# A change to a kernel

A Trainium2 kernel in Tile for eight cores. Each change is traced through the code before it is run; then its result is given, and at the end why.

## The inputs

From the reference program:

~~~python
D_MODEL = 2048
BATCH = 1
SEQ = 256
DEPTH = 1
MIX_WIDTH = D_MODEL
GROUP_WIDTH = MIX_WIDTH // 4
HEAD_DIM = 128
N_HEADS_PER_MIXER = GROUP_WIDTH // HEAD_DIM
CHUNK = 128
SHORT_CONV = 3
CONFORMER_CONV = 31
POOL_WINDOWS = (2, 4, 8, 16)
POOL_GROUP = GROUP_WIDTH // len(POOL_WINDOWS)
D_FF = ((8 * D_MODEL // 3 + 255) // 256) * 256
PLE_DIM = 256
EPS = 1e-6
A_COLS = 2 * GROUP_WIDTH
B_COLS = 3 * GROUP_WIDTH
C_COLS = 2 * GROUP_WIDTH
D_COLS = GROUP_WIDTH
IN_COLS = A_COLS + B_COLS + C_COLS + D_COLS
kernel_name = "hybrid_sgu_conv_conformer_pool_trunk"
_drawn_inputs = setup_float32
def setup_float32(seed: int = 0) -> dict:
    key = jax.random.key(0)
    ks = jax.random.split(key, 24)
    f = jnp.float32
    L, D, G, H, hd = DEPTH, D_MODEL, GROUP_WIDTH, N_HEADS_PER_MIXER, HEAD_DIM
    nrm = lambda k, shape, scale: jax.random.normal(k, shape, f) * scale
    gain = lambda k, shape: 1.0 + 0.05 * jax.random.normal(k, shape, f)
    return {
        "x": jax.random.normal(ks[0], (BATCH, SEQ, D), f),
        "p": jax.random.normal(ks[1], (DEPTH, BATCH, SEQ, PLE_DIM), f),
        "norm_mix_g": gain(ks[2], (L, D)),
        "w_in": nrm(ks[3], (L, D, IN_COLS), D ** -0.5),
        "sgu_ln_g": gain(ks[4], (L, H, hd)),
        "sgu_ln_b": nrm(ks[5], (L, H, hd), 0.02),
        "sgu_w": nrm(ks[6], (L, H, CHUNK, CHUNK), CHUNK ** -0.5),
        "sgu_b": gain(ks[7], (L, H, CHUNK)),
        "sc_conv_w": nrm(ks[8], (L, SHORT_CONV, G), SHORT_CONV ** -0.5),
        "cf_conv_w": nrm(ks[9], (L, CONFORMER_CONV, G), CONFORMER_CONV ** -0.5),
        "cf_conv_b": nrm(ks[10], (L, G), 0.02),
        "cf_ln_g": gain(ks[11], (L, G)),
        "cf_ln_b": nrm(ks[12], (L, G), 0.02),
        "pool_w": nrm(ks[13], (L, len(POOL_WINDOWS), POOL_GROUP, POOL_GROUP), POOL_GROUP ** -0.5),
        "pool_scale": 0.5 + 0.1 * jax.random.normal(ks[14], (L, G), f),
        "w_out": nrm(ks[15], (L, MIX_WIDTH, D), MIX_WIDTH ** -0.5),
        "norm_ffn_g": gain(ks[16], (L, D)),
        "w_gate": nrm(ks[17], (L, D, D_FF), D ** -0.5),
        "w_up": nrm(ks[18], (L, D, D_FF), D ** -0.5),
        "w_down": nrm(ks[19], (L, D_FF, D), D_FF ** -0.5),
        "norm_ple_g": gain(ks[20], (L, D)),
        "w_ple_gate": nrm(ks[21], (L, D, D), D ** -0.5),
        "w_ple_proj": nrm(ks[22], (L, PLE_DIM, D), PLE_DIM ** -0.5),
        "final_norm_g": gain(ks[23], (D,)),
    }
def setup_float32(seed=0):
    import zlib
    import numpy as np
    out = dict(_drawn_inputs(seed))
    spreads = {}
    factors = {'sgu_ln_g': 5.978,
     'sgu_ln_b': 28.433,
     'sgu_b': 4.227,
     'cf_conv_b': 5.047,
     'cf_ln_g': 3.636,
     'cf_ln_b': 8.0,
     'norm_ple_g': 34.316,
     'pool_scale': 3.359,
     'norm_ffn_g': 3.495}
    for name, (base, spread) in spreads.items():
        noise = np.random.default_rng([zlib.crc32(name.encode()), seed]).standard_normal(out[name].shape)
        drawn = base * np.exp(spread * noise) if base else spread * noise
        out[name] = __import__('jax').numpy.asarray(drawn.astype(out[name].dtype))
    for name, factor in factors.items():
        out[name] = (out[name] * factor).astype(out[name].dtype)
    return out
def setup_inputs():
    return {k: jnp.asarray(v).astype(jnp.bfloat16) for k, v in setup_float32(0).items()}
~~~

## The kernel

This version passes the check below.

~~~python
import concourse.bass as bass
from concourse import mybir
from concourse.masks import make_identity
ALL = ("core_a", "core_b", "hbm")
AB = ("core_a", "core_b")
BF = mybir.dt.bfloat16
F32 = mybir.dt.float32
ACT = mybir.ActivationFunctionType
ALU = mybir.AluOpType
ET = mybir.EngineType
EPS = 1e-6
D = 2048
SQD = float(D) ** 0.5
GROUPS = [list(range(8))]
def input_shard_spec():
    return {
        "w_in": (None, None, ALL),
        "w_out": (None, None, ALL),
        "w_gate": (None, None, ALL),
        "w_up": (None, None, ALL),
        "w_down": (None, ALL, None),
        "w_ple_gate": (None, None, ALL),
        "w_ple_proj": (None, None, ALL),
        "sgu_ln_g": (None, AB, None),
        "sgu_ln_b": (None, AB, None),
        "sgu_w": (None, AB, None, None),
        "sgu_b": (None, AB, None),
        "sc_conv_w": (None, None, AB),
        "cf_conv_w": (None, None, AB),
        "cf_conv_b": (None, AB),
        "cf_ln_g": (None, AB),
        "cf_ln_b": (None, AB),
        "pool_w": (None, AB, None, None),
        "pool_scale": (None, AB),
        "norm_ffn_g": (None, ALL),
        "norm_ple_g": (None, ALL),
        "final_norm_g": (ALL,),
    }
def kernel(tc, ins, outs):
    with tc.manual_schedule(engines={ET.PE, ET.Pool, ET.SP, ET.DVE, ET.Activation}):
        body(tc, ins, outs)
def body(tc, ins, outs):
    nc = tc.nc
    out = outs[0]
    SYNC = mybir.DependencyInfo(mybir.DependencyClass.Sync, mybir.DependencyReason.DATA)
    with tc.sbuf_pool(name="sb", bufs=1) as sb, tc.psum_pool(name="ps", bufs=1) as ps:
        def T(shape, dt, name, tag=None):
            return sb.tile(shape, dt, name=name, tag=tag or name)
        def big():
            return ps.tile([128, 512], F32, name="big", tag="big", bufs=4)
        def sm():
            return ps.tile([128, 512], F32, name="sm", tag="sm", bufs=4)
        zr = T([128, 8, 160], BF, "zr")
        cst = T([128, 8, 6], F32, "cst")
        obd = T([128, 8, 256], BF, "obd")
        oa = T([128, 8, 128], BF, "oa")
        o2 = T([128, 8, 128], BF, "o2")
        y10 = [T([128, 8, 128], BF, f"y10_{j}") for j in range(2)]
        y11 = T([128, 8, 256], BF, "y11")
        s1t = [T([128, 9, 1], F32, f"s1_{n}") for n in range(2)]
        pr0 = T([128, 8, 256], BF, "pr0")
        pr1 = [T([128, 8, 128], BF, f"pr1_{j}") for j in range(2)]
        y20 = T([128, 8, 256], BF, "y20")
        y21 = [T([128, 8, 128], BF, f"y21_{j}") for j in range(2)]
        s2t = [T([128, 9, 1], F32, f"s2_{n}") for n in range(2)]
        fo = [[T([128, 8, 128], BF, f"fo_{n}{j}") for j in range(2)] for n in range(2)]
        s3t = [T([128, 9, 2], F32, f"s3_{n}") for n in range(2)]
        s1, s2, s3 = ([t[:, 0:8] for t in ts] for ts in (s1t, s2t, s3t))
        shared = [zr, cst, obd, oa, o2, pr0, y20, y11] + y10 + s1 + pr1 + y21 + s2 + fo[0] + fo[1] + s3
        with tc.collective(replica_groups=GROUPS, shared_outs=[t[:] for t in shared], sems=24) as cc:
            sem_i = [0]
            def bcast(dst, src, **kw):
                s = cc.sems[sem_i[0]]
                sem_i[0] += 1
                inc = cc.remote_dma_broadcast_einops(dst[:], src, remote_sem=s, **kw)
                cc.wait_inc(s, inc, acquire=[dst[:]])
                return cc.last_trigger
            GATHER = "R p c -> S p R c"
            onesb = T([128, 128], BF, "onesb")
            nc.vector.memset(onesb[:], 1.0)
            ident = T([128, 128], BF, "ident")
            make_identity(nc, ident[:])
            wq = []
            def wload(dst, src, after=None, deep=None):
                i = nc.sync.dma_start(out=dst, in_=src)
                if deep and len(wq) >= deep:
                    tc.add_manual_dep(i.ins, wq[-deep].ins.name, SYNC, reason="pace")
                if after is not None:
                    tc.add_manual_dep(i.ins, after.ins.name, SYNC, reason="gate")
                wq.append(i)
            x = ins["x"][0]
            xs = T([128, 2, D], BF, "xs")
            gm = T([16, 128], BF, "gm")
            nc.scalar.dma_start(out=gm[:], in_=ins["norm_mix_g"][0].rearrange("(k p) -> k p", p=128))
            wload(xs[:, 0, :], x[0:128, :])
            w_in = T([128, 16, 512], BF, "w_in")
            win = ins["w_in"][0].rearrange("(k p) c -> p k c", p=128)
            for q in range(4):
                wload(w_in[:, 4 * q:4 * q + 4, :], win[:, 4 * q:4 * q + 4, :], deep=3)
                if q == 0:
                    wload(xs[:, 1, :], x[128:256, :])
            junk = T([128, D], BF, "junk")
            nc.scalar.activation(junk[:, 0:1], onesb[:, 0:1], ACT.Gelu_apprx_tanh)
            stk = T([34, 128], BF, "stk")
            stv = T([8, 128], BF, "stv")
            nc.scalar.dma_start(out=stk[0:31, :], in_=ins["cf_conv_w"][0])
            nc.scalar.dma_start(out=stk[31:34, :], in_=ins["sc_conv_w"][0])
            sguw = T([128, 128], BF, "sguw")
            nc.scalar.dma_start(out=sguw[:], in_=ins["sgu_w"][0, 0])
            poolw = T([128, 128], BF, "poolw")
            nc.scalar.dma_start(out=poolw[:], in_=ins["pool_w"][0, 0])
            def sload(dst, src):
                nc.gpsimd.dma_start(out=dst, in_=src)
            sload(stv[0:1, :], ins["sgu_ln_g"][0])
            sload(stv[1:2, :], ins["cf_ln_g"][:, :])
            sload(stv[2:3, :], ins["cf_ln_b"][:, :])
            sload(stv[3:4, :], ins["pool_scale"][:, :])
            sload(stv[4:6, :], ins["norm_ffn_g"][0].rearrange("(k p) -> k p", p=128))
            sload(stv[6:8, :], ins["norm_ple_g"][0].rearrange("(k p) -> k p", p=128))
            sgulb = T([1, 128], BF, "sgulb")
            sload(sgulb[:], ins["sgu_ln_b"][0])
            sgub = T([1, 128], BF, "sgub")
            sload(sgub[:], ins["sgu_b"][0])
            cfb = T([1, 128], BF, "cfb")
            sload(cfb[:], ins["cf_conv_b"][:, :])
            pid_sp = nc.sync.partition_id()
            xo = T([128, 2, 256], BF, "xo")
            wload(xo[:], x[:, bass.ds(pid_sp * 256, 256)].rearrange("(n p) c -> p n c", p=128))
            w_out = T([128, 16, 256], BF, "w_out")
            wo = ins["w_out"][0].rearrange("(k p) c -> p k c", p=128)
            pn = T([128, 2, 256], BF, "pn")
            wload(pn[:], ins["p"][0, 0].rearrange("(n p) c -> p n c", p=128))
            wproj = T([128, 2, 256], BF, "wproj")
            wload(wproj[:], ins["w_ple_proj"][0].rearrange("(k p) c -> p k c", p=128))
            for q in (3, 2, 1):
                wload(w_out[:, 4 * q:4 * q + 4, :], wo[:, 4 * q:4 * q + 4, :])
            wgu = {g: T([128, 16, 512], BF, f"wgu{g}") for g in range(3)}
            wg = ins["w_gate"][0].rearrange("(k p) c -> p k c", p=128)
            wu = ins["w_up"][0].rearrange("(k p) c -> p k c", p=128)
            ORDER = (2, 0, 1)
            later = [(w_out[:, 0:4, :], wo[:, 0:4, :])]
            for g in ORDER:
                cs = slice(448, 704) if g == 2 else slice(256 * g, 256 * g + 256)
                for w, off in ((wg, 0), (wu, 256)):
                    for q in range(4):
                        later.append((wgu[g][:, 4 * q:4 * q + 4, off:off + 256], w[:, 4 * q:4 * q + 4, cs]))
            wd = T([128, 6, D], BF, "wd")
            wdn = ins["w_down"][0]
            later.append((wd[0:64, 5, :], wdn[640:704, :]))
            for q in range(4):
                cs = slice(512 * q, 512 * q + 512)
                later.append((wd[:, 0:5, cs], wdn[0:640, cs].rearrange("(k p) c -> p k c", p=128)))
            late = T([128, 8192], BF, "late", "w_in")
            wple = late[:, 0:4096].rearrange("p (k c) -> p k c", k=16)
            parts_ = late[:, 4096:8192].rearrange("p (n s c) -> p n s c", n=2, s=8)
            wp = ins["w_ple_gate"][0].rearrange("(k p) c -> p k c", p=128)
            for q in range(2):
                later.append((wple[:, 8 * q:8 * q + 8, :], wp[:, 8 * q:8 * q + 8, :]))
            gfin = T([128, 256], BF, "gfin")
            later.append((gfin[:], ins["final_norm_g"][:].partition_broadcast(128)))
            def more(count, after=None, deep=None):
                for i in range(count):
                    if later:
                        wload(*later.pop(0), after=after if i == 0 else None, deep=deep)
            more(3)
            onesf = T([128, 128], F32, "onesf")
            nc.vector.memset(onesf[:], 1.0)
            for t in s1t + s2t + s3t:
                nc.vector.memset(t[:, 8:9, :], EPS * D / t.shape[2])
            mhalf = T([128, 2], F32, "mhalf")
            nc.vector.memset(mhalf[:], -0.5)
            tab = T([128, 8, 5], F32, "tab")
            nc.vector.memset(tab[:], 0.0)
            nc.vector.memset(tab[:, 1:8:2, 0:1], 1.0)
            nc.vector.memset(tab[:, 2:8, 1:2], 1.0)
            nc.vector.memset(tab[:, 4:8, 2:3], 1.0)
            nc.vector.memset(tab[:, 6:8, 3:4], 1.0)
            for h in range(4):
                nc.vector.memset(tab[:, 2 * h:2 * h + 2, 4:5], float(2 << h))
            def power(dst, src, n=1):
                nc.gpsimd.tensor_tensor(out=dst, in0=src, in1=mhalf[:, 0:n], op=ALU.pow)
            def rsqrt(dst, src, eps, n=1):
                nc.vector.tensor_scalar(dst, src, eps, None, op0=ALU.add)
                power(dst, dst, n)
            def rowcol(cols):
                for i, col in enumerate(cols):
                    nc.vector.tensor_scalar(dg[i][:], identf[:], col, SQD, op0=ALU.mult, op1=ALU.mult)
            def rowcast(dst, n=2):
                b = sm()
                for i in range(n):
                    nc.tensor.matmul(b[:, 128 * i:128 * i + 128], onesf[:], dg[i][:], start=True, stop=True)
                nc.vector.tensor_copy(dst, b[:, 0:128 * n])
            def warm(n):
                b = sm()
                for _ in range(n):
                    nc.tensor.matmul(b[:, 0:128], onesb[:], onesb[:], start=True, stop=True)
            warm(26)
            gp_ = sm()
            nc.tensor.matmul(gp_[:, 0:16], gm[:], ident[0:16, 0:16], start=True, stop=True)
            g_mix = T([128, 16], F32, "g_mix")
            nc.vector.tensor_copy(g_mix[:], gp_[:, 0:16])
            xT = T([128, 16, 256], BF, "xT")
            ssx = T([128, 2], F32, "ssx")
            rx = T([128, 2], F32, "rx")
            rxb = T([128, 256], F32, "rxb")
            dg = [T([128, 128], F32, f"dg{i}") for i in range(2)]
            identf = T([128, 128], F32, "identf")
            zp = [big() for _ in range(4)]
            def tpose(n, k4):
                tp = sm()
                for k in range(4):
                    kk = 4 * k4 + k
                    nc.tensor.matmul(tp[:, 128 * k:128 * k + 128], xs[:, n, 128 * kk:128 * kk + 128], ident[:], start=True, stop=True)
                ks = slice(4 * k4, 4 * k4 + 4)
                if k4 == 1:
                    for k in range(4):
                        kk = 4 * k4 + k
                        nc.scalar.activation(xT[:, kk, 128 * n:128 * n + 128], tp[:, 128 * k:128 * k + 128], ACT.Copy, scale=g_mix[:, kk:kk + 1])
                else:
                    nc.vector.tensor_tensor(out=xT[:, ks, 128 * n:128 * n + 128], in0=tp[:].rearrange("p (k t) -> p k t", k=4), in1=g_mix[:, ks].unsqueeze(2).to_broadcast([128, 4, 128]), op=ALU.mult)
            def zmm(k4, n0, n1):
                for c in range(4):
                    for k in range(4 * k4, 4 * k4 + 4):
                        nc.tensor.matmul(zp[c][:, 128 * n0:128 * n1], w_in[:, k, 128 * c:128 * c + 128], xT[:, k, 128 * n0:128 * n1], start=(k == 0 and n0 == 0), stop=(k == 15))
            zs = T([128, 8, 160], BF, "zs")
            diag = T([128, 34, 128], BF, "diag")
            vec = T([128, 8], F32, "vec")
            cvw = T([128, 34], F32, "cvw")
            wmT = T([128, 128], BF, "wmT")
            rw = T([1, 128], BF, "rw")
            bsgu = T([128, 128], F32, "bsgu")
            pos = T([128, 128], F32, "pos")
            nc.gpsimd.iota(pos[:], pattern=[[1, 128]], base=1, channel_multiplier=0, allow_small_or_imprecise_dtypes=True)
            nc.gpsimd.memset(zs[:, 0:8:2, 0:32], 0.0)
            nc.gpsimd.tensor_copy(identf[:], ident[:])
            def make_diag(eng, a, b):
                eng.tensor_tensor(out=diag[:, a:b, :], in0=ident[:].unsqueeze(1).to_broadcast([128, b - a, 128]), in1=cvw[:, a:b].unsqueeze(2).to_broadcast([128, b - a, 128]), op=ALU.mult)
            t0 = T([128, 1], F32, "t0")
            rcnt = T([128, 128], F32, "rcnt")
            for k4 in range(4):
                tpose(0, k4)
            nc.scalar.activation(junk[:], xs[:, 0, :], ACT.Square, accum_out=ssx[:, 0:1])
            warm(6)
            zmm(0, 0, 1)
            for k4 in range(4):
                tpose(1, k4)
            nc.scalar.activation(junk[:], xs[:, 1, :], ACT.Square, accum_out=ssx[:, 1:2])
            zmm(0, 1, 2)
            cv_ps = sm()
            nc.tensor.matmul(cv_ps[:, 0:34], stk[:], ident[0:34, 0:34], start=True, stop=True)
            nc.vector.tensor_scalar(cvw[:, 0:31], cv_ps[:, 0:31], 0.5, None, op0=ALU.mult)
            nc.vector.tensor_copy(cvw[:, 31:34], cv_ps[:, 31:34])
            make_diag(nc.gpsimd, 31, 34)
            make_diag(nc.vector, 0, 8)
            rsqrt(rx[:], ssx[:], EPS * D, 2)
            make_diag(nc.gpsimd, 14, 31)
            rowcol([rx[:, 0:1], rx[:, 1:2]])
            me = T([128, 5], F32, "me")
            pid_v = nc.vector.partition_id()
            nc.vector.tensor_copy(me[:], tab[:, bass.ds(pid_v, 1), :].rearrange("p a c -> p (a c)"))
            nc.vector.tensor_scalar(t0[:], me[:, 0:1], 128.0, None, op0=ALU.mult)
            nc.vector.tensor_scalar(rcnt[:], pos[:], t0[:, 0:1], me[:, 4:5], op0=ALU.add, op1=ALU.min)
            nc.vector.reciprocal(rcnt[:], rcnt[:])
            zmm(1, 0, 2)
            make_diag(nc.vector, 8, 14)
            rowcast(rxb[:])
            zmm(2, 0, 2)
            zmm(3, 0, 2)
            for c in range(4):
                nc.vector.tensor_tensor(out=zs[:, 2 * c + 1, 0:32], in0=zp[c][:, 96:128], in1=rxb[:, 96:128], op=ALU.mult)
                zi = nc.vector.tensor_tensor(out=zs[:, 2 * c:2 * c + 2, 32:160], in0=zp[c][:, 0:256].rearrange("p (n t) -> p n t", n=2), in1=rxb[:].rearrange("p (n t) -> p n t", n=2), op=ALU.mult)
            wt_ps = sm()
            nc.tensor.matmul(wt_ps[:, 0:128], sguw[:], ident[:], start=True, stop=True)
            nc.vector.tensor_copy(wmT[:], wt_ps[:, 0:128])
            bcast(zr, zs[:], rearrange="R p S t -> S p R t")
            more(5, after=zi)
            nc.gpsimd.affine_select(out=wmT[:], in_=wmT[:], pattern=[[1, 128]], compare_op=ALU.is_ge, fill=0.0, base=0, channel_multiplier=-1)
            vp = sm()
            nc.tensor.matmul(vp[:, 0:8], stv[:], ident[0:8, 0:8], start=True, stop=True)
            nc.scalar.activation(vec[:, 0:6], vp[:, 0:6], ACT.Copy)
            nc.scalar.activation(vec[:, 6:8], vp[:, 6:8], ACT.Copy, scale=0.5 * SQD)
            warm(6)
            rw_ps = sm()
            nc.tensor.matmul(rw_ps[0:1, 0:128], onesb[:, 0:1], wmT[:], start=True, stop=True)
            nc.scalar.activation(rw[:], rw_ps[0:1, 0:128], ACT.Copy)
            warm(6)
            bs_ps = sm()
            nc.tensor.matmul(bs_ps[:, 0:128], sgulb[:], rw[:], start=True, stop=False)
            nc.tensor.matmul(bs_ps[:, 0:128], onesb[0:1, :], sgub[:], start=False, stop=True)
            nc.scalar.activation(bsgu[:], bs_ps[:, 0:128], ACT.Copy)
            nc.gpsimd.memset(wd[64:128, 5, :], 0.0)
            latef = T([128, 8, 256], F32, "latef", "xT")
            h1 = [latef[:, n] for n in range(2)]
            pph = [latef[:, 2 + n] for n in range(2)]
            h2 = [latef[:, 4 + n] for n in range(2)]
            h3 = [latef[:, 6 + n] for n in range(2)]
            pT = T([128, 2, 256], BF, "pT")
            def p_transpose():
                for n in range(2):
                    tp = sm()
                    for k in range(2):
                        nc.tensor.matmul(tp[:, 128 * k:128 * k + 128], pn[:, n, 128 * k:128 * k + 128], ident[:], start=True, stop=True)
                    nc.scalar.activation(pT[:, :, 128 * n:128 * n + 128], tp[:, 0:256].rearrange("p (k t) -> p k t", k=2), ACT.Copy)
            def p_project():
                for n in range(2):
                    tp = sm()
                    for k in range(2):
                        nc.tensor.matmul(tp[:, 0:256], pT[:, k, 128 * n:128 * n + 128], wproj[:, k, :], start=(k == 0), stop=(k == 1))
                    nc.scalar.activation(pph[n], tp[:, 0:256], ACT.Copy, scale=0.5)
            p_transpose()
            warm(4)
            obds = T([128, 256], BF, "obds")
            oas = T([128, 128], BF, "oas")
            os2 = T([128, 128], BF, "os2")
            th = T([128, 160], F32, "th")
            nc.scalar.activation(th[:], zr[:, 6, :], ACT.Tanh, scale=0.5)
            guv = T([128, 2, 128], BF, "guv")
            nc.scalar.activation(guv[:, 1, :], zr[:, 1, 32:160], ACT.Gelu_apprx_tanh)
            nc.scalar.activation(guv[:, 0, :], zr[:, 0, 32:160], ACT.Gelu_apprx_tanh)
            hc = T([128, 160], BF, "hc")
            nc.vector.tensor_tensor(out=hc[:], in0=zr[:, 4, :], in1=zr[:, 2, :], op=ALU.mult)
            hh = T([128, 160], BF, "hh")
            nc.vector.scalar_tensor_tensor(out=hh[:], in0=th[:], scalar=1.0, in1=zr[:, 5, :], op0=ALU.add, op1=ALU.mult)
            nc.scalar.activation(junk[:, 0:1], onesb[:, 0:1], ACT.Silu)
            scp = sm()
            for j in range(3):
                nc.tensor.matmul(scp[:, 0:128], diag[:, 31 + j, :], hc[:, 30 + j:158 + j], start=(j == 0), stop=(j == 2))
            vt = sm()
            nc.tensor.matmul(vt[:, 0:128], guv[:, 1, :], ident[:], start=True, stop=True)
            cp = sm()
            def conv(a, b):
                for j in range(a, b):
                    nc.tensor.matmul(cp[:, 0:128], hh[:, 2 + j:130 + j], diag[:, j, :], start=(j == 0), stop=False)
            conv(0, 31)
            nc.tensor.matmul(cp[:, 0:128], onesb[0:1, :], cfb[:], start=False, stop=True)
            d = zr[:, 7, :]
            pa = T([128, 160], F32, "pa")
            pb = T([128, 160], F32, "pb")
            pc = T([128, 128], F32, "pc")
            pz = T([128, 128], BF, "pz")
            nc.gpsimd.tensor_tensor(out=pa[:, 1:160], in0=d[:, 1:160], in1=d[:, 0:159], op=ALU.add)
            vst6 = T([128, 6], F32, "vst6")
            vmv = T([128, 2], F32, "vmv")
            vr = T([128, 1], F32, "vr")
            nc.vector.scalar_tensor_tensor(out=pb[:, 3:160], in0=pa[:, 1:158], scalar=me[:, 1:2], in1=pa[:, 3:160], op0=ALU.mult, op1=ALU.add)
            nc.vector.bn_stats(out=vst6[:], in_=vt[:, 0:128])
            nc.vector.scalar_tensor_tensor(out=pa[:, 7:160], in0=pb[:, 3:156], scalar=me[:, 2:3], in1=pb[:, 7:160], op0=ALU.mult, op1=ALU.add)
            nc.vector.bn_aggr(out=vmv[:], in_=vst6[:])
            rsqrt(vr[:], vmv[:, 1:2], EPS)
            nc.vector.tensor_tensor(out=obds[:, 0:128], in0=scp[:, 0:128], in1=zr[:, 3, 32:160], op=ALU.mult)
            nc.vector.scalar_tensor_tensor(out=pb[:, 15:160], in0=pa[:, 7:152], scalar=me[:, 3:4], in1=pa[:, 15:160], op0=ALU.mult, op1=ALU.add)
            nc.vector.tensor_tensor(out=pc[:], in0=pb[:, 32:160], in1=rcnt[:], op=ALU.mult)
            nc.vector.tensor_tensor(out=pz[:], in0=pc[:], in1=d[:, 32:160], op=ALU.subtract)
            st6 = T([128, 6], F32, "st6")
            nc.vector.bn_stats(out=st6[:], in_=cp[:, 0:128])
            vh = T([128, 128], BF, "vh")
            nc.vector.tensor_scalar(vh[:], vt[:, 0:128], vmv[:, 0:1], vr[:, 0:1], op0=ALU.subtract, op1=ALU.mult)
            bcast(cst, st6[:], repeat=GATHER)
            pp = sm()
            nc.tensor.matmul(pp[:, 0:128], poolw[:], pz[:], start=True, stop=True)
            spp = sm()
            nc.tensor.matmul(spp[:, 0:128], vh[:], wmT[:], start=True, stop=True)
            nc.scalar.activation(obds[:, 128:256], pp[:, 0:128], ACT.Copy, scale=vec[:, 3:4])
            bcast(obd, obds[:], repeat=GATHER)
            sp2 = T([128, 128], F32, "sp2")
            nc.vector.scalar_tensor_tensor(out=sp2[:], in0=spp[:, 0:128], scalar=vec[:, 0:1], in1=bsgu[:], op0=ALU.mult, op1=ALU.add)
            nc.vector.tensor_tensor(out=oas[:], in0=sp2[:], in1=guv[:, 0, :], op=ALU.mult)
            bcast(oa, oas[:], repeat=GATHER)
            hps = [[big(), big()] for n in range(2)]
            def xadd(n):
                for j in range(2):
                    nc.tensor.matmul(hps[n][j][:, 0:128], xo[:, n, 128 * j:128 * j + 128], ident[:], start=True, stop=False)
            def omm(n, src, ks, base):
                for j in range(2):
                    for k in ks:
                        gi = base(k)
                        nc.tensor.matmul(hps[n][j][:, 0:128], w_out[:, k, 128 * j:128 * j + 128], src[:, 2 * (k % 4) + n, 128 * gi:128 * gi + 128], start=False, stop=(k == 11))
            BDK = (4, 5, 6, 7, 12, 13, 14, 15)
            for n in range(2):
                xadd(n)
            p_project()
            warm(22)
            cm = T([128, 2], F32, "cm")
            nc.vector.bn_aggr(out=cm[:], in_=cst[:].rearrange("p (h n) c -> p n h c", n=2)[:, bass.ds(pid_v % 2, 1)].rearrange("p n h c -> p (n h) c"))
            cr = T([128, 1], F32, "cr")
            rsqrt(cr[:], cm[:, 1:2], EPS)
            ch = T([128, 128], BF, "ch")
            nc.vector.tensor_scalar(ch[:], cp[:, 0:128], cm[:, 0:1], cr[:, 0:1], op0=ALU.subtract, op1=ALU.mult)
            chp = sm()
            nc.tensor.matmul(chp[:, 0:128], ch[:], ident[:], start=True, stop=True)
            gs = nc.scalar.activation(os2[:], chp[:, 0:128], ACT.Silu, scale=vec[:, 1:2], bias=vec[:, 2:3])
            bcast(o2, os2[:], repeat=GATHER)
            more(2, after=gs)
            def o_mm(n):
                omm(n, obd, BDK, lambda k: 0 if k < 8 else 1)
                omm(n, oa, range(4), lambda k: 0)
                omm(n, o2, range(8, 12), lambda k: 0)
            def sumsq(sq, name):
                sp_ = sm()
                for j in range(2):
                    nc.tensor.matmul(sp_[:, 0:1], sq[:, 128 * j:128 * j + 128], onesb[:, 0:1], start=(j == 0), stop=(j == 1))
                so = T([128, 1], F32, name)
                nc.vector.tensor_copy(so[:], sp_[:, 0:1])
                return so
            def total_r(parts, name):
                tot = T([128, 1], F32, name + "t")
                nc.vector.tensor_reduce(out=tot[:], in_=parts, axis=mybir.AxisListType.X, op=ALU.add)
                r = T([128, 1], F32, name + "r")
                power(r[:], tot[:])
                return r
            h1g = T([128, 2, 256], F32, "h1g")
            mid = T([128, 8, 256], BF, "mid", "xs")
            sqs = []
            for n in range(2):
                o_mm(n)
                y1s = mid[:, n]
                yi = nc.vector.tensor_scalar(y1s[:, 0:128], hps[n][0][:, 0:128], vec[:, 4:5], None, op0=ALU.mult)
                nc.scalar.activation(y1s[:, 128:256], hps[n][1][:, 0:128], ACT.Copy, scale=vec[:, 5:6])
                if n == 0:
                    for j in range(2):
                        bcast(y10[j], y1s[:, 128 * j:128 * j + 128], repeat=GATHER)
                    more(2, after=yi)
                else:
                    bcast(y11, y1s, repeat=GATHER)
                sq = mid[:, 2 + n]
                for j in range(2):
                    js = slice(128 * j, 128 * j + 128)
                    nc.scalar.activation(sq[:, js], hps[n][j][:, 0:128], ACT.Square)
                for j in range(2):
                    js = slice(128 * j, 128 * j + 128)
                    nc.vector.tensor_copy(h1[n][:, js], hps[n][j][:, 0:128])
                sqs.append(sq)
            for n in range(2):
                for j in range(2):
                    js = slice(128 * j, 128 * j + 128)
                    nc.vector.tensor_scalar(h1g[:, n, js], h1[n][:, js], vec[:, 6 + j:7 + j], None, op0=ALU.mult)
            def sums1():
                for n in range(2):
                    so = sumsq(sqs[n], f"as{n}")
                    t = bcast(s1[n], so[:], repeat=GATHER)
                more(100, after=t, deep=4)
            acts = [T([128, 6, 128], BF, f"act{n}") for n in range(2)]
            rb01 = T([128, 256], F32, "rb01")
            rbs = [rb01[:, 128 * n:128 * n + 128] for n in range(2)]
            for n in range(2):
                nc.gpsimd.memset(acts[n][64:128, 5, :], 0.0)
            nc.vector.tensor_copy(wgu[2][:, :, 256:320], wgu[2][:, :, 448:512])
            v2 = lambda ap: ap.rearrange("p (j t) -> p j t", j=2)
            pend = []
            def gate_up_mm(n, g):
                gp = big()
                w = wgu[g]
                if g < 2:
                    cols = [w[:, :, 128 * c:128 * c + 128] for c in range(4)]
                else:
                    cols = [w[:, :, c:c + 128] for c in (64, 192, 320)]
                cs_ = (0, 1, 2, 3) if g < 2 else (0, 2, 1)
                if n == 0 and g == ORDER[0]:
                    for j in range(2):
                        for c in cs_:
                            for r_ in range(8):
                                nc.tensor.matmul(gp[:, 128 * c:128 * c + 128], cols[c][:, 2 * r_ + j], y10[j][:, r_, :], start=(j == 0 and c == 0 and r_ == 0), stop=(j == 1 and r_ == 7 and c == cs_[-1]))
                        if j == 0:
                            sums1()
                    return gp
                for c in cs_:
                    if g == ORDER[0] and c == 2:
                        finish0()
                    for k in range(16):
                        src = y10[k % 2][:, k // 2, :] if n == 0 else y11[:, k // 2, 128 * (k % 2):128 * (k % 2) + 128]
                        nc.tensor.matmul(gp[:, 128 * c:128 * c + 128], cols[c][:, k], src, start=(k == 0), stop=(k == 15))
                return gp
            def gate_up_out(n, g, gp):
                act, rb = acts[n], rbs[n]
                rb2 = rb.unsqueeze(1).to_broadcast([128, 2, 128])
                t_ = sb.tile([128, 256], F32, name="fft", tag="fft", bufs=2)
                s_ = sb.tile([128, 256], F32, name="ffs", tag="ffs", bufs=2)
                u_ = sb.tile([128, 256], F32, name="ffu", tag="ffu", bufs=2)
                if g < 2:
                    nc.vector.tensor_tensor(out=v2(t_[:]), in0=v2(gp[:, 0:256]), in1=rb2, op=ALU.mult)
                    nc.scalar.activation(s_[:], t_[:], ACT.Silu)
                    nc.vector.tensor_tensor(out=v2(u_[:]), in0=v2(gp[:, 256:512]), in1=rb2, op=ALU.mult)
                    nc.vector.tensor_tensor(out=act[:, 2 * g:2 * g + 2, :], in0=v2(s_[:]), in1=v2(u_[:]), op=ALU.mult)
                else:
                    nc.scalar.activation(u_[0:64, 128:256], gp[64:128, 128:256], ACT.Copy)
                    nc.vector.tensor_tensor(out=t_[:, 0:128], in0=gp[:, 0:128], in1=rb, op=ALU.mult)
                    nc.vector.tensor_tensor(out=t_[0:64, 128:256], in0=gp[0:64, 128:256], in1=rb[0:64, :], op=ALU.mult)
                    nc.scalar.activation(s_[:, 0:128], t_[:, 0:128], ACT.Silu)
                    nc.scalar.activation(s_[0:64, 128:256], t_[0:64, 128:256], ACT.Silu)
                    nc.vector.tensor_tensor(out=u_[:, 0:128], in0=gp[:, 256:384], in1=rb, op=ALU.mult)
                    nc.vector.tensor_tensor(out=u_[0:64, 128:256], in0=u_[0:64, 128:256], in1=rb[0:64, :], op=ALU.mult)
                    nc.vector.tensor_tensor(out=act[:, 4, :], in0=s_[:, 0:128], in1=u_[:, 0:128], op=ALU.mult)
                    nc.vector.tensor_tensor(out=act[0:64, 5, :], in0=s_[0:64, 128:256], in1=u_[0:64, 128:256], op=ALU.mult)
            def finish0():
                tot = T([128, 2], F32, "ftot")
                for i in range(2):
                    nc.vector.tensor_reduce(out=tot[:, i:i + 1], in_=s1t[i][:, :, 0], axis=mybir.AxisListType.X, op=ALU.add)
                rf = T([128, 2], F32, "rf")
                power(rf[:], tot[:], 2)
                rowcol([rf[:, 0:1], rf[:, 1:2]])
                rowcast(rb01[:])
                gate_up_out(0, ORDER[0], pend[0])
            def gate_up(n, g):
                gp = gate_up_mm(n, g)
                if n == 0 and g == ORDER[0]:
                    pend.append(gp)
                else:
                    gate_up_out(n, g, gp)
            def down(n, cts, eng):
                dp = big()
                for c, ct in enumerate(cts):
                    for i, k in enumerate((4, 5, 0, 1, 2, 3)):
                        nc.tensor.matmul(dp[:, 128 * c:128 * c + 128], wd[:, k, 128 * ct:128 * ct + 128], acts[n][:, k, :], start=(i == 0), stop=(i == 5))
                return dp
            def evac(dst, src, i):
                if i % 2 == 0:
                    nc.vector.tensor_copy(dst, src)
                else:
                    nc.scalar.activation(dst, src, ACT.Copy)
            def down0():
                part = parts_[:, 0]
                for q in range(4):
                    dp = down(0, range(4 * q, 4 * q + 4), q)
                    evac(part[:, 2 * q:2 * q + 2, :].rearrange("p a b -> p (a b)"), dp[:], q)
                bcast(pr0, part, rearrange="R p S c -> S p R c")
            def down1(j, mid_=None):
                part = parts_[:, 1].rearrange("p s (j t) -> p j s t", j=2)[:, j]
                for q, (a, b) in enumerate(((0, 4), (4, 8)) if j == 0 else ((0, 4), (4, 6), (6, 8))):
                    dp = down(1, [2 * s + j for s in range(a, b)], q)
                    evac(part[:, a:b, :], dp[:, 0:128 * (b - a)].rearrange("p (s t) -> p s t", s=b - a), q + j)
                    if q == 0 and mid_:
                        mid_()
                bcast(pr1[j], part, rearrange="R p S c -> S p R c")
            plef = T([128, 8, 256], F32, "plef", "w_out")
            pts, phs = [[plef[:, 2 * i + n] for n in range(2)] for i in range(2)]
            hsum, gfs = plef[:, 4], plef[:, 5]
            y2s = [mid[:, 4 + n] for n in range(2)]
            sq2 = [mid[:, 6 + n] for n in range(2)]
            def fold(n, j):
                js = slice(128 * j, 128 * j + 128)
                if n == 0:
                    hs = hsum[:, js]
                    nc.vector.tensor_reduce(out=hs, in_=pr0[:, :, js].rearrange("p r c -> p c r"), axis=mybir.AxisListType.X, op=ALU.add)
                else:
                    hp = sm()
                    hs = hp[:, 0:128]
                    for r_ in range(8):
                        nc.tensor.matmul(hs, ident[:], pr1[j][:, r_, :], start=(r_ == 0), stop=(r_ == 7))
                nc.vector.scalar_tensor_tensor(out=y2s[n][:, js], in0=hs, scalar=vec[:, 6 + j:7 + j], in1=h1g[:, n, js], op0=ALU.mult, op1=ALU.add)
                if n == 1:
                    bcast(y21[j], y2s[1][:, js], repeat=GATHER)
                nc.vector.tensor_tensor(out=h2[n][:, js], in0=hs, in1=h1[n][:, js], op=ALU.add)
                nc.scalar.activation(sq2[n][:, js], h2[n][:, js], ACT.Square)
            h2p = [[T([128, 256], BF, f"h2p{n}{i}") for i in range(2)] for n in range(2)]
            def h2_split(n, j):
                js = slice(128 * j, 128 * j + 128)
                hi, lo = h2p[n]
                nc.scalar.activation(hi[:, js], h2[n][:, js], ACT.Copy)
                nc.vector.tensor_tensor(out=lo[:, js], in0=h2[n][:, js], in1=hi[:, js], op=ALU.subtract)
            def h2_t(n):
                h2t = sm()
                for j in range(2):
                    js = slice(128 * j, 128 * j + 128)
                    for i in range(2):
                        nc.tensor.matmul(h2t[:, js], h2p[n][i][:, js], ident[:], start=(i == 0), stop=(i == 1))
                return h2t
            def ple_mm(n, gp, j):
                for r_ in range(8):
                    k = 2 * r_ + j
                    lhs = y20[:, r_, 128 * j:128 * j + 128] if n == 0 else y21[j][:, r_, :]
                    nc.tensor.matmul(gp[:, 0:256], lhs, wple[:, k, :], start=(j == 0 and r_ == 0), stop=(j == 1 and r_ == 7))
            def ple_r(n):
                return total_r(s2t[n][:, :, 0], f"p{n}")
            def ple_out(n, gp, h2t, r, mid_=None):
                pt = pts[n]
                fs = T([128, 256], BF, f"fs{n}")
                fq = T([128, 2], F32, f"fq{n}")
                jj = [slice(0, 128), slice(128, 256)]
                for js in jj:
                    nc.scalar.activation(pt[:, js], gp[:, js], ACT.Tanh, scale=r[:, 0:1])
                for js in jj:
                    nc.vector.scalar_tensor_tensor(out=pt[:, js], in0=pt[:, js], scalar=1.0, in1=pph[n][:, js], op0=ALU.add, op1=ALU.mult)
                for j, js in enumerate(jj):
                    nc.vector.tensor_tensor(out=h3[n][:, js], in0=h2t[:, js], in1=pt[:, js], op=ALU.add)
                    nc.scalar.activation(junk[:, js], h3[n][:, js], ACT.Square, accum_out=fq[:, j:j + 1])
                    if j == 0 and mid_:
                        mid_()
                for j, js in enumerate(jj):
                    nc.vector.tensor_tensor(out=fs[:, js], in0=h3[n][:, js], in1=gfs[:, js], op=ALU.mult)
                bcast(fo[n][0], fs[:, 0:128], repeat=GATHER)
                bcast(s3[n], fq[:], repeat=GATHER)
                bcast(fo[n][1], fs[:, 128:256], repeat=GATHER)
            fins = T([128, 2, 8, 256], BF, "fins", "diag")
            def final_r(n):
                return total_r(s3t[n][:].rearrange("p r c -> p (r c)"), f"o{n}")
            def final(n, r):
                fin = fins[:, n]
                for q in range(2):
                    qs = slice(4 * q, 4 * q + 4)
                    for j in range(2):
                        o_ = fin[:, qs, 128 * j:128 * j + 128]
                        if q == 1 and j == 0:
                            nc.scalar.activation(o_, fo[n][j][:, qs, :], ACT.Copy, scale=r[:, 0:1])
                        else:
                            nc.vector.tensor_scalar(o_, fo[n][j][:, qs, :], r[:, 0:1], None, op0=ALU.mult)
                    nc.sync.dma_start(out=out[0, 128 * n:128 * n + 128, 1024 * q:1024 * q + 1024], in_=fin[:, qs, :].rearrange("p r c -> p (r c)"))
            for g in ORDER:
                for n in range(2):
                    gate_up(n, g)
            down0()
            down1(0)
            for j in range(2):
                fold(0, j)
            bcast(y20, y2s[0], repeat=GATHER)
            def half0():
                so = sumsq(sq2[0], "bs0")
                bcast(s2[0], so[:], repeat=GATHER)
                for j in range(2):
                    h2_split(0, j)
                nc.gpsimd.tensor_scalar(gfs, gfin[:], SQD, None, op0=ALU.mult)
            down1(1, half0)
            r0 = ple_r(0)
            fold(1, 0)
            h2t0 = h2_t(0)
            gp0 = sm()
            ple_mm(0, gp0, 0)
            fold(1, 1)
            ple_mm(0, gp0, 1)
            so = sumsq(sq2[1], "bs1")
            bcast(s2[1], so[:], repeat=GATHER)
            for j in range(2):
                h2_split(1, j)
            gp1 = sm()
            ple_mm(1, gp1, 0)
            h2t1 = h2_t(1)
            r1 = []
            ple_out(0, gp0, h2t0, r0, lambda: r1.append(ple_r(1)))
            ple_mm(1, gp1, 1)
            ple_out(1, gp1, h2t1, r1[0])
            final(0, final_r(0))
            final(1, final_r(1))
~~~

## The check

Each version is built for the chip and then run in the instruction-level simulator with its race detector on. The run must end, and the outputs must be finite and agree with the reference within bounds. A version can fail by a data race, a semaphore race, a deadlock, NaN or inf, wrong values, a read of memory that it has not written, or a refusal by the build. The simulator fills memory that was never written with NaN and refuses most reads of bytes that still belong to an earlier tile. Tile gives a tile its slot at its first write; tiles of one tag take their slots in the order in which the code first writes them, while other ready work may be reordered; a deadlock over slots is found when the kernel is built. The race detector takes semaphore waits and drains, with what follows from them, as order. Queue order serves between TensorE's matmuls and transposes, except in the row-tile case below; on another engine it does not order a compute instruction's write after an earlier compute instruction's read, whatever the distance. It also counts as data races, when nothing orders them, two engines on one PSUM bank and 32-partition quadrant, reads included; two matmuls from different row tiles of one tiling mode into one bank and quadrant; and two Pool instructions in which different Q7 cores both read or both write the same 16 partitions, the cores being counted from each operand's start partition. A wait on an engine's compute instruction covers its earlier compute instructions. Most reads of SBUF or PSUM bytes last written under another tensor's name are refused, padding included.

## Change 1, to the kernel above

~~~diff
--- before.py
+++ after.py
@@ -263,31 +263,22 @@
             nc.vector.reciprocal(rcnt[:], rcnt[:])
             zmm(1, 0, 2)
             make_diag(nc.vector, 8, 14)
+            zmm(2, 0, 2)
             rowcast(rxb[:])
-            zmm(2, 0, 2)
             zmm(3, 0, 2)
             for c in range(4):
                 nc.vector.tensor_tensor(out=zs[:, 2 * c + 1, 0:32], in0=zp[c][:, 96:128], in1=rxb[:, 96:128], op=ALU.mult)
                 zi = nc.vector.tensor_tensor(out=zs[:, 2 * c:2 * c + 2, 32:160], in0=zp[c][:, 0:256].rearrange("p (n t) -> p n t", n=2), in1=rxb[:].rearrange("p (n t) -> p n t", n=2), op=ALU.mult)
             wt_ps = sm()
             nc.tensor.matmul(wt_ps[:, 0:128], sguw[:], ident[:], start=True, stop=True)
-            nc.vector.tensor_copy(wmT[:], wt_ps[:, 0:128])
-            bcast(zr, zs[:], rearrange="R p S t -> S p R t")
-            more(5, after=zi)
+            nc.scalar.activation(wmT[:], wt_ps[:, 0:128], ACT.Copy)
             nc.gpsimd.affine_select(out=wmT[:], in_=wmT[:], pattern=[[1, 128]], compare_op=ALU.is_ge, fill=0.0, base=0, channel_multiplier=-1)
             vp = sm()
             nc.tensor.matmul(vp[:, 0:8], stv[:], ident[0:8, 0:8], start=True, stop=True)
             nc.scalar.activation(vec[:, 0:6], vp[:, 0:6], ACT.Copy)
             nc.scalar.activation(vec[:, 6:8], vp[:, 6:8], ACT.Copy, scale=0.5 * SQD)
-            warm(6)
-            rw_ps = sm()
-            nc.tensor.matmul(rw_ps[0:1, 0:128], onesb[:, 0:1], wmT[:], start=True, stop=True)
-            nc.scalar.activation(rw[:], rw_ps[0:1, 0:128], ACT.Copy)
-            warm(6)
-            bs_ps = sm()
-            nc.tensor.matmul(bs_ps[:, 0:128], sgulb[:], rw[:], start=True, stop=False)
-            nc.tensor.matmul(bs_ps[:, 0:128], onesb[0:1, :], sgub[:], start=False, stop=True)
-            nc.scalar.activation(bsgu[:], bs_ps[:, 0:128], ACT.Copy)
+            bcast(zr, zs[:], rearrange="R p S t -> S p R t")
+            more(6, after=zi)
             nc.gpsimd.memset(wd[64:128, 5, :], 0.0)
             latef = T([128, 8, 256], F32, "latef", "xT")
             h1 = [latef[:, n] for n in range(2)]
@@ -308,7 +299,15 @@
                         nc.tensor.matmul(tp[:, 0:256], pT[:, k, 128 * n:128 * n + 128], wproj[:, k, :], start=(k == 0), stop=(k == 1))
                     nc.scalar.activation(pph[n], tp[:, 0:256], ACT.Copy, scale=0.5)
             p_transpose()
-            warm(4)
+            rw_ps = sm()
+            nc.tensor.matmul(rw_ps[0:1, 0:128], onesb[:, 0:1], wmT[:], start=True, stop=True)
+            nc.scalar.activation(rw[:], rw_ps[0:1, 0:128], ACT.Copy)
+            warm(12)
+            bs_ps = sm()
+            nc.tensor.matmul(bs_ps[:, 0:128], sgulb[:], rw[:], start=True, stop=False)
+            nc.tensor.matmul(bs_ps[:, 0:128], onesb[0:1, :], sgub[:], start=False, stop=True)
+            nc.scalar.activation(bsgu[:], bs_ps[:, 0:128], ACT.Copy)
+            warm(10)
             obds = T([128, 256], BF, "obds")
             oas = T([128, 128], BF, "oas")
             os2 = T([128, 128], BF, "os2")
@@ -366,6 +365,7 @@
             nc.vector.scalar_tensor_tensor(out=sp2[:], in0=spp[:, 0:128], scalar=vec[:, 0:1], in1=bsgu[:], op0=ALU.mult, op1=ALU.add)
             nc.vector.tensor_tensor(out=oas[:], in0=sp2[:], in1=guv[:, 0, :], op=ALU.mult)
             bcast(oa, oas[:], repeat=GATHER)
+            nc.vector.tensor_copy(wgu[2][:, :, 256:320], wgu[2][:, :, 448:512])
             hps = [[big(), big()] for n in range(2)]
             def xadd(n):
                 for j in range(2):
@@ -444,7 +444,6 @@
             rbs = [rb01[:, 128 * n:128 * n + 128] for n in range(2)]
             for n in range(2):
                 nc.gpsimd.memset(acts[n][64:128, 5, :], 0.0)
-            nc.vector.tensor_copy(wgu[2][:, :, 256:320], wgu[2][:, :, 448:512])
             v2 = lambda ap: ap.rearrange("p (j t) -> p j t", j=2)
             pend = []
             def gate_up_mm(n, g):
@@ -604,10 +603,12 @@
                         else:
                             nc.vector.tensor_scalar(o_, fo[n][j][:, qs, :], r[:, 0:1], None, op0=ALU.mult)
                     nc.sync.dma_start(out=out[0, 128 * n:128 * n + 128, 1024 * q:1024 * q + 1024], in_=fin[:, qs, :].rearrange("p r c -> p (r c)"))
-            for g in ORDER:
+            for g in ORDER[:2]:
                 for n in range(2):
                     gate_up(n, g)
+            gate_up(0, ORDER[2])
             down0()
+            gate_up(1, ORDER[2])
             down1(0)
             for j in range(2):
                 fold(0, j)
~~~

### Trace

1. Hunks in diff order.
- `zmm(2, 0, 2)` moves ahead of `rowcast(rxb[:])`. The two touch the four `zp` big banks and one `sm` slot.
- `wmT` is filled by ScalarE `ACT.Copy` instead of VectorE.
- `bcast(zr, ...)` moves below the `affine_select` and the `vec` copies. `more(5, after=zi)` becomes `more(6, after=zi)`.
- The `rw_ps`/`bs_ps` block moves below `p_transpose()`. The warm counts change from 6, 6, 4 to 12, 10. The order of `sm` slots changes.
- The `wgu[2]` column copy moves up, from after the `acts` memsets to just after `bcast(oa, ...)`.
- The gate/up loop is split. `down0()` now runs between `gate_up(0, ORDER[2])` and `gate_up(1, ORDER[2])`, which changes the order of `big` slots and `acts`.

2. `zmm(2)` before `rowcast`. Does this break the accumulation in `zp`? `start=(k == 0 and n0 == 0)` fires only in `zmm(0, 0, 1)`, once per bank. The Trainium skill's PSUM page says that such a matmul clears the bits of its whole bank. Columns 128:256 are therefore clear when `zmm(0, 1, 2)` writes them, so its k=0 overwrites, and k=1..15 add. `zmm(2)` covers k=8..11 and `zmm(3)` covers k=12..15, still in that order. `rowcast` writes an `sm` tile, which is another bank. Its operands `dg[i]` come from `rowcol`, issued earlier on VectorE, and that chain does not wait for any `zmm(2)`. The multiplies by `rxb` still follow both. Sums and order are the same.

3. `wmT` on ScalarE. The read is an fp32 PSUM bank and the write is bf16 in SBUF, both allowed for ScalarE. The writer precedes `affine_select`, which reads and rewrites `wmT` on Pool. `rw_ps` and `spp` read it later under the same name. The chain is PE, ScalarE, Pool, PE, each edge pointing to a later line. ScalarE's own queue before it holds only the squares and `tpose` copies. There is no loop back.

4. `bcast(zr, ...)` lower down. Does it change semaphore numbering? `sem_i` advances once per call. Zr is still the first call, so it takes `cc.sems[0]`. The counts by name are zr 1; cst, obd, oa, o2 4; y10 2; y11 1; s1 2; pr0 1; pr1 2; y20 1; y21 2; s2 2; fo 4; s3 2. That is 24, equal to `sems=24`. The engine that issues or waits is inside `bcast`'s unprinted callee. The calls put in front need only `wt_ps`, `vp` and `stv`, all local, so no remote arrival is needed to reach the send. `zs` is complete at `zi` and is not rewritten afterwards. The first reader of `zr` is `nc.scalar.activation(th[:], zr[:, 6, :], ...)`, still below.

5. Moved `rw`/`bsgu`. New first writes in tag `sm`: `wt_ps`, `vp`, two `p_transpose` tiles, `rw_ps`, warm, `bs_ps`, warm, then `scp`, `vt`, `cp`, `pp`. With four slots, `rw_ps` takes the slot of `wt_ps`, whose only reader is the `wmT` copy, long issued. Warm takes that of `vp`, read by the two `vec` copies. `bs_ps` and the last warm take the two transposes' slots, read by the `pT` copies. ScalarE order is wmT, vec, vec, pT, pT, rw, bsgu; each waits only for an earlier PE line. `scp` follows `rw_ps`, `vt` follows a warm with no reader, `cp` follows `bs_ps`, read into `bsgu`, and `pp` follows the last warm. No holder waits on its successor.

6. Values of that block. `rw` sums the masked `wmT`, since `affine_select` still precedes it. `bs_ps` opens with `start=True` and closes with the second matmul without start, with nothing of its bank between. `bsgu` is read in `sp2`, below. The `vec` columns are written before `scale=vec[:, 3:4]`. These values are unchanged.

7. The early `wgu[2]` copy. Does it read columns 448:512 before all four `wu` pieces are issued? Count `later`: index 0 is `w_out[:, 0:4, :]`, 1..4 are `wg` for g=2, 5..8 are `wu` for g=2. `more(3)` pops 0..2. `more(6)` pops 3..8, including q=3 of `wu`. The copy covers k=0..15 at 448:512, so it needs indices 5..8, and all are traced above it. With five pops index 8 would have been missing; the sixth closes that.

8. Does anything write `wgu[2]` again after the copy, and is the overwrite of 256:320 right? The next pops are indices 9 and 10 (`wgu[0]`), then two, then the remaining 20 of 33, none of them g=2. Up columns 512:704 sit locally at 320:512, and the gate's at 64:256. After copying 448:512 to 256:320, slices 64, 192 and 320 hold gate, gate tail plus up tail, and up. Input and output columns are disjoint, so the split-half mode of VectorE has no overlap.

9. VectorE now waits for DMAs there. Could that cycle? The first of the six loads is gated by `zi`, a VectorE instruction already past. The others have no `after` and no `deep`. Earlier SP loads pace only on DMA completions and none needs a VectorE line below the copy. It stalls `bn_aggr` for a while, and no more than that.

10. Shifted loads. `more(2, after=gs)` now carries `wgu[0]` q0, q1 of gate, and `more(100, ...)` still empties the list, including `wd`, `wple` and `gfin`. The `late` slot (tag `w_in`) is first written there, after `zmm(3)` is traced. Every consumer is later.

11. The split loop. ORDER is (2, 0, 1): trips (2,n0), (2,n1), (0,n0), (0,n1), (1,n0), then `down0`, then (1,n1). `down0` reads `acts[0]` k=0..5: k=4,5 from g=2 via `finish0` in trip two, with rows 64:128 of k=5 zeroed by Pool; k=0,1 from g=0; k=2,3 from g=1, the trip immediately before. All are written earlier. `down1(0)` reads `acts[1]` after (1,n1), which writes its k=2,3.

12. `big` slots: the five gp tiles, then four dp, then gp(1,n1). The dp tiles reuse slots of gp(2,n1), gp(0,n0), gp(0,n1), gp(1,n0), whose readers are issued earlier on VectorE and ScalarE. gp(1,n1) reuses dp q=0, freed by `evac`, which VectorE issues before `gate_up_out(1, 1)`. PE order down q0..q3 then gp matches this, so no cycle appears. `fft`/`ffs`/`ffu` keep the same sequence of tiles.

13. `down0` writes `parts_[:, 0]` and sends `pr0` earlier; `down1` writes the disjoint `parts_[:, 1]`. `pr0` is read only in `fold(0, j)`, later, under the same acquire. Bcast order is still pr0 before pr1. The late read is covered.

14. Weighing. No changed place leads to a failure. The riskiest new access is the early `wgu[2]` copy, reading the last `wu` piece; `more(6, after=zi)` issues that piece first. What remains open is the unprinted engine placement within `bcast`. The forecast is that the version passes.

Verdict before the run: it passes the check (chance of passing: 92 in 100).

### Result

The version passed the check.

## Why change 1 passed

A near version read memory that it had not written, or went out of bounds:

~~~text
concourse.bass_interp.WorkerFailure: Worker process crashed during simulation: 1 (exit code 1), 2 (exit code 1), 3 (exit code 1), 4 (exit code 1), 5 (exit code 1), 6 (exit code 1), 7 (exit code 1), 8 (exit code 1)
Worker 1 raised RuntimeError: Attempt to read data for sbuf tensor wgu2_182 (id: 49) accessed memory that's partially uninitialized
(The other workers' errors are in this exception's `raised`, and on stderr.)
~~~

From that version to this one:

~~~diff
--- before.py
+++ after.py
@@ -279,5 +279,5 @@
             nc.scalar.activation(vec[:, 6:8], vp[:, 6:8], ACT.Copy, scale=0.5 * SQD)
             bcast(zr, zs[:], rearrange="R p S t -> S p R t")
-            more(5, after=zi)
+            more(6, after=zi)
             nc.gpsimd.memset(wd[64:128, 5, :], 0.0)
             latef = T([128, 8, 256], F32, "latef", "xT")
~~~

The place most easily broken is the early copy `nc.vector.tensor_copy(wgu[2][:, :, 256:320], wgu[2][:, :, 448:512])`, now just after `bcast(oa, ...)`. It reads all 16 k rows of the up half, which four loads from `wu` fill.

In `later`, index 0 is the `w_out` piece, 1 to 4 are the gate pieces of `wgu[2]`, and 5 to 8 its up pieces. `more(3)` takes 0 to 2. `more(6, after=zi)` takes 3 to 8, so the last up piece, `[:, 12:16, 256:512]`, is issued in the code before the copy, and Tile generates the wait for it.

The near version had `more(5, after=zi)`, which ends at index 7. Index 8 then goes out with `more(2, after=gs)`, below the copy, so rows 12 to 15 of columns 448:512 had no writer at the read. The message names `wgu2_182` as "partially uninitialized", which fits; the exact bytes are worked out from the code.

In the kernel before the change, `more(5)` was enough because the copy stood after the `acts` memsets, below `more(2, after=gs)`. The deciding rule, that a read of memory not written is refused, comes from the check and the message.

On a chip. No chip run of this version is shown, and a pass in the simulator leaves that open.

The trace in hindsight. The forecast was right. Step 7 decided it: pops 3 to 8 cover indices 5 to 8, and it says that with five pops "index 8 would have been missing", which the near run bears out. Step 3 is false in "holds only the squares and `tpose` copies": ScalarE's queue also holds the five `nc.scalar.dma_start` loads, and the `ACT.Gelu_apprx_tanh` activation on `junk`, ahead of them. Step 4 is false in "need only `wt_ps`, `vp` and `stv`": the `vp` matmul also reads `ident`. Neither alters the conclusion, since all of these are local and earlier. Step 4 left the callee of `bcast` open; the pass settles in the simulator that its placement causes no failure here. It also shows that the slot orders of steps 5 and 12 bring no deadlock.

To carry over. When a read of a buffer filled piecewise from a queue of deferred loads moves earlier, count the queue's pops traced above the new place and check that every piece the read covers is among them.
